# A change to a kernel

A Trainium2 kernel in raw Bass. Each change is traced through the code before it is run; then its result is given, and at the end why.

## The inputs

From the reference program:

~~~python
D_MODEL = 1024
BATCH = 1
SEQ = 1024
DEPTH = 1
D_RNN = D_MODEL
RNN_BLOCKS = 8
RNN_BLOCK_W = D_RNN // RNN_BLOCKS
CONV_RNN = 4
RG_LRU_C = 8.0
DIFF_HEADS = 4
DIFF_HEAD_DIM = 64
DIFF_QK = DIFF_HEADS * 2 * DIFF_HEAD_DIM
DIFF_WIDTH = DIFF_HEADS * 2 * DIFF_HEAD_DIM
FOX_HEADS = 8
FOX_HEAD_DIM = 64
FOX_WIDTH = FOX_HEADS * FOX_HEAD_DIM
N_BUCKETS = 32
MAX_EXACT = N_BUCKETS // 2
MAX_DISTANCE = 128
Q_BLOCK = 128
D_FF = ((8 * D_MODEL // 3 + 127) // 128) * 128
CONV_FFN = 3
N_BRANCH = 3
EPS = 1e-6
IN_WIDTHS = (D_RNN, D_RNN, DIFF_QK, DIFF_QK, DIFF_WIDTH, FOX_WIDTH, FOX_WIDTH, FOX_WIDTH, FOX_HEADS, N_BRANCH * D_MODEL)
N_IN = int(sum(IN_WIDTHS))
IN_SPLITS = tuple(int(v) for v in np.cumsum(IN_WIDTHS)[:-1])
MIX_WIDTH = 2 * D_MODEL
SSD_WIDTH = MIX_WIDTH // 2
SSD_HEAD_DIM = 64
SSD_HEADS = SSD_WIDTH // SSD_HEAD_DIM
SSD_GROUPS = 2
SSD_HEADS_PER_GROUP = SSD_HEADS // SSD_GROUPS
SSD_STATE = 128
SSD_CONV = 4
SSD_CHUNK = 128
HGRN_WIDTH = MIX_WIDTH // 4
def setup_inputs(seed=0):
    out = dict(first_inputs(seed))
    for name, value in second_inputs(seed + 1).items():
        if name != "x":
            out[name + "_2"] = value
    return out
def setup_inputs(seed=0):
    import zlib
    import numpy as np
    out = dict(_drawn_inputs(seed))
    spreads = {}
    factors = {'rg_b_r': 64.0,
     'rg_b_i': 55.795,
     'diff_lq1': 8.0,
     'diff_subln_g': 4.408,
     'gate_b': 8.0,
     'norm2_g': 4.648,
     'ffn_conv_b': 4.464,
     'ssd_d_2': 2.671}
    for name, (base, spread) in spreads.items():
        noise = np.random.default_rng([zlib.crc32(name.encode()), seed]).standard_normal(out[name].shape)
        drawn = base * np.exp(spread * noise) if base else spread * noise
        out[name] = __import__('jax').numpy.asarray(drawn.astype(out[name].dtype))
    for name, factor in factors.items():
        out[name] = (out[name] * factor).astype(out[name].dtype)
    return out
~~~

## The kernel

This version passes the check below. Parts that the changes do not touch are left out, as marked.

~~~python
from contextlib import ExitStack, contextmanager
import numpy as np
import concourse.bass as bass
from concourse import mybir
F32 = mybir.dt.float32
F32R = mybir.dt.float32r
BF16 = mybir.dt.bfloat16
BF16 = mybir.dt.bfloat16
I32 = mybir.dt.int32
ALU = mybir.AluOpType
ACT = mybir.ActivationFunctionType
AX = mybir.AxisListType
P = 128
SEQ = 1024
D = 1024
NB = SEQ // P
KD = D // P
HALF = 512
# ... lines 19 to 33 left out
    sem = Sems(core.pool)
# ... lines 35 to 40 left out
def sbuf(core, ctx, name, shape, dtype=F32):
    core.serial += 1
    tensor = ctx.enter_context(core.nc.sbuf_tensor(f"{name}_{core.serial}", shape, dtype))
    assert core.nc.sbuf_base <= core.limit, name
    return tensor
def psum(core, ctx, name, shape, dtype=F32):
    core.serial += 1
    return ctx.enter_context(core.nc.psum_tensor(f"{name}_{core.serial}", shape, dtype))
class WeightTiles:
    def __init__(self, core, ctx, sem, nk, width=P, name="w", slots=2, ready=True):
        self.sem, self.nk, self.width, self.name, self.slots, self.ready = sem, nk, width, name, slots, ready
        if name == "w":
            self.raw, self.high, self.low = ([tile_view(core.w_slots[part][s], nk, width) for s in range(slots)]
                                             for part in ("raw", "high", "low"))
        else:
            self.raw = [sbuf(core, ctx, f"{name}_raw{s}", [P, nk, width]) for s in range(slots)]
            self.high = [sbuf(core, ctx, f"{name}_high{s}", [P, nk, width], F32R) for s in range(slots)]
            self.low = [sbuf(core, ctx, f"{name}_low{s}", [P, nk, width], F32R) for s in range(slots)]
# ... lines 59 to 62 left out
    def open_pool(self, pool):
        for slot in range(self.slots):
            pool.sem_inc(self.s("raw_free", slot), 1 + self.ready)
            if self.ready:
                pool.sem_inc(self.s("low", slot), 1)
# ... lines 68 to 70 left out
    def load(self, sp, slot, turn, src, nk=None):
# ... lines 72 to 76 left out
        sp.dma_start(self.raw[slot][:, 0:nk, :], src.rearrange("(k p) n -> p k n", p=P)).then_inc(self.s("loaded", slot), 16)
    def split_high(self, act, slot, turn, nk=None):
# ... lines 79 to 83 left out
        act.activation(self.high[slot][:, 0:nk, :], self.raw[slot][:, 0:nk, :], ACT.Copy).then_inc(self.s("high", slot), 1)
    def split_low(self, pool, slot, turn, nk=None):
        nk = nk or self.nk
        if self.given(turn):
            return
        pool.wait_ge(self.s("high", slot), turn + (1 - self.ready))
        pool.tensor_tensor(self.low[slot][:, 0:nk, :], self.raw[slot][:, 0:nk, :], self.high[slot][:, 0:nk, :].bitcast(F32),
                           ALU.subtract).then_inc(self.s("low", slot), 1)
        pool.wait_ge(self.s("low", slot), turn + 1)
        pool.sem_inc(self.s("raw_free", slot), 1)
    def wait(self, pe, slot, turn):
        pe.wait_ge(self.s("low", slot), turn + 1)
    def multiply(self, pe, slot, out, high, low, nk=None, halves=False):
        nk = nk or self.nk
        for h in range(SEQ // HALF):
            cols = slice(h * HALF, (h + 1) * HALF)
# ... lines 100 to 107 left out
class Ahead:
    def __init__(self, core, sem, tiles, W=None, turns=(0, 0)):
        self.sem, self.tiles, self.W, self.turns = sem, tiles, W, turns
# ... lines 111 to 115 left out
        for slot, src in self.tiles:
# ... lines 117 to 120 left out
    def split_high(self, act, *slots):
        for slot, src in self.tiles:
            if slots and slot not in slots:
                continue
            raw, high, _ = self.views(slot, src)
# ... lines 126 to 129 left out
    def split_low(self, pool, *slots):
        for slot, src in self.tiles:
            if slots and slot not in slots:
                continue
            raw, high, low = self.views(slot, src)
            pool.wait_ge(self.sem(f"ahead_high{slot}"), 1)
            pool.tensor_tensor(low, raw, high.bitcast(F32), ALU.subtract)
def columns(w, *starts):
    return [(slot, w[:, at:at + P]) for slot, at in enumerate(starts)]
def stage_norm_to_channels(core, src_tile, gain_vec, src_dram=None, ahead=()):
    nc = core.nc
    AH, AL, ident = core.AH, core.AL, core.ident
    with stage(core) as (ctx, sem):
        A = Ahead(core, sem, ahead)
        gain = sbuf(core, ctx, "gain", [P, D])
        squares = sbuf(core, ctx, "squares", [P, 2, D])
        scaled = sbuf(core, ctx, "scaled", [P, 2, D])
        total = sbuf(core, ctx, "total", [P, NB])
        root = sbuf(core, ctx, "root", [P, NB])
        rstd = sbuf(core, ctx, "rstd", [P, NB])
        turned = psum(core, ctx, "turned", [P, 2, KD, P])
        with nc.Block() as block:
# ... lines 152 to 165 left out
            def _(act):
                def square(b):
                    if src_dram is not None:
                        act.wait_ge(sem(f"x_loaded{b}"), 16)
                    act.activation(squares[:, b % 2, :], src_tile[:, b, :], ACT.Square, accum_out=total[:, b:b + 1]).then_inc(sem("squared"), 1)
                    act.wait_ge(sem("squared"), b + 1)
                    act.activation(root[:, b:b + 1], total[:, b:b + 1], ACT.Sqrt, scale=1.0 / D, bias=core.eps[:, 0:1]).then_inc(sem("root"), 1)
# ... lines 173 to 178 left out
                    act.activation(AH[:, :, b * P:(b + 1) * P], turned[:, b % 2, :, :], ACT.Copy).then_inc(sem("high"), 1)
# ... lines 180 to 186 left out
                        pe.wait_ge(sem("scaled"), b + 1)
# ... lines 188 to 192 left out
            def _(dve):
                dve.sem_inc(sem("turned_free"), 2)
                dve.wait_ge(sem("gain_loaded"), 16)
                def scale(b):
                    dve.wait_ge(sem("root"), b + 1)
                    dve.reciprocal(rstd[:, b:b + 1], root[:, b:b + 1]).then_inc(sem("rstd"), 1)
                    dve.wait_ge(sem("rstd"), b + 1)
# ... lines 200 to 202 left out
                                             in1=gain[:, :], op0=ALU.mult, op1=ALU.mult).then_inc(sem("scaled"), 1)
# ... lines 204 to 208 left out
                    dve.wait_ge(sem("high"), b + 1)
# ... lines 210 to 224 left out
    core = Core(nc, io)
    core.serial = 0
    core.limit = nc.sbuf_top
    core.pool = [ctx.enter_context(nc.semaphore(f"stage_sem{i}")) for i in range(120)]
    core.ident = sbuf(core, ctx, "ident", [P, P])
    core.ones = sbuf(core, ctx, "ones", [P, P])
    core.eps = sbuf(core, ctx, "eps", [P, 1])
    core.w_at = nc.sbuf_base
    core.w_slots = {part: [sbuf(core, ctx, f"w_{part}{s}", [P, D], dtype) for s in range(2)]
                    for part, dtype in (("raw", F32), ("high", F32R), ("low", F32R))}
    core.act_at = nc.sbuf_base
    core.AH = sbuf(core, ctx, "act_high", [P, KD, SEQ], F32R)
    core.AL = sbuf(core, ctx, "act_low", [P, KD, SEQ], F32R)
    return core
def per_channel(vector, chunks=None):
# ... lines 240 to 251 left out
        self.sem, self.name = sem, name
# ... lines 253 to 283 left out
def stage_rnn(core, ahead):
    nc, io = core.nc, core.io
    w_in = io["w_in"][0]
    AH, AL, YH, YL = core.AH, core.AL, core.YH, core.YL
    with stage(core) as (ctx, sem):
# ... lines 289 to 297 left out
        xc, G, R, I, A, Q, Hs = (sbuf(core, ctx, n, [P, SEQ]) for n in ("xc", "gelu", "r", "i", "a", "q", "h"))
# ... lines 299 to 301 left out
        with nc.Block() as block:
# ... lines 303 to 317 left out
            def _(pool):
                W.open_pool(pool)
                def turn(n):
                    for slot in range(2):
                        W.split_low(pool, slot, n)
                first_then_loop(pool, KD, turn)
                nxt.split_low(pool)
# ... lines 325 to 344 left out
            def _(act):
# ... lines 346 to 350 left out
                def chunk(n, more):
                    act.wait_ge(W.s("used", 0), n + 2)
                    act.wait_ge(sem("xc_free"), n + 1)
                    act.activation(xc[:, :], flat(pX), ACT.Identity, scale=taps[:, 3, bass.ds(n, 1)],
# ... lines 355 to 360 left out
                    act.wait_ge(sem("yl"), n + 1)
# ... lines 362 to 370 left out
                    act.activation(A[:, :], R[:, :], ACT.Exp, scale=rate[:, 0, bass.ds(n, 1)]).then_inc(sem("a"), 1)
                    act.activation(R[:, :], R[:, :], ACT.Tanh, scale=rate[:, 1, bass.ds(n, 1)]).then_inc(sem("tanh"), 1)
                    act.wait_ge(sem("one_minus_a2"), n + 1)
                    act.activation(Q[:, :], Q[:, :], ACT.Sqrt).then_inc(sem("root"), 1)
                    act.wait_ge(sem("y"), n + 1)
                    act.activation(YH[:, bass.ds(n, 1), :].squeeze(1), G[:, :], ACT.Copy).then_inc(sem("yh"), 1)
                over_loop(act, KD, chunk)
            @block.vector
# ... lines 379 to 385 stand in the diff
                SP_.on_dve(dve, minus_a[:, :], soft[:, :])
                dve.wait_ge(SP_.s("out"), 1)
                dve.tensor_scalar(rate[:, 0, :], soft[:, :], -8.0, None, ALU.mult).then_inc(sem("rate"), 1)
                dve.tensor_scalar(rate[:, 1, :], soft[:, :], 8.0, None, ALU.mult).then_inc(sem("rate"), 1)
                with dve.Fori(0, KD) as n:
                    x = flat(pX)
# ... lines 392 to 408 left out
                    dve.wait_ge(sem("root"), n + 1)
# ... lines 410 to 417 left out
                    dve.tensor_tensor(YL[:, bass.ds(n, 1), :].squeeze(1), G[:, :], YH[:, bass.ds(n, 1), :].squeeze(1).bitcast(F32),
                                      ALU.subtract).then_inc(sem("yl"), 1)
# ... lines 420 to 422 left out
def stage_branches(core, parts, ahead, part_in=None, part_out=None):
    nc, io = core.nc, core.io
    w_in = io["w_in"][0]
    AH, AL, YH, YL = core.AH, core.AL, core.YH, core.YL
    NP = len(parts)
    with stage(core) as (ctx, sem):
# ... lines 429 to 436 left out
        with nc.Block() as block:
            @block.sync
            def _(sp):
                for j, (g, _, _, _) in enumerate(parts):
                    sp.dma_start(gate_b[:, j, :], per_channel(io["gate_b"][0, g])).then_inc(sem("gate_b"), 16)
                def load(n):
# ... lines 443 to 445 left out
                    if part_in is not None:
                        sp.wait_ge(sem("other_free"), n + 1)
                        sp.dma_start(other[:, :], part_in.rearrange("n p s -> (n p) s")[bass.ds(n * P, P), :]).then_inc(sem("other"), 16)
                def store(n):
                    if part_out is not None:
# ... lines 451 to 459 left out
                if part_out is not None:
# ... lines 461 to 523 left out
def stage_rows(core, XH, XL, nk, w, acc, whole=None, load_acc=None, add=True):
    nc = core.nc
    G = ROWS_K
    NG = nk // G
    with stage(core) as (ctx, sem):
        W = WeightTiles(core, ctx, sem, G, HALF)
        out = psum(core, ctx, "rows", [P, NB, HALF])
        tiles = [(half, kg) for half in range(2) for kg in range(NG)]
        with nc.Block() as block:
# ... lines 533 to 551 left out
            def _(pe):
                W.open_pe(pe)
                for t, (half, kg) in enumerate(tiles):
                    W.wait(pe, t % 2, t // 2)
                    for b in range(NB):
                        if half and kg == 0:
                            pe.wait_ge(sem("added"), b + 1)
                        steps = slice(b * P, (b + 1) * P)
                        for k in range(G):
                            kk = kg * G + k
# ... lines 562 to 570 left out
            def _(dve):
# ... lines 572 to 577 left out
                for half in range(2):
                    cols = slice(half * HALF, (half + 1) * HALF)
# ... lines 580 to 586 left out
                            dve.tensor_tensor(acc[:, b, cols], acc[:, b, cols], out[:, b, :], ALU.add).then_inc(sem("added"), 1)
                        else:
                            dve.tensor_copy(acc[:, b, cols], out[:, b, :]).then_inc(sem("added"), 1)
BUCKETS, MAX_DIST = 32, 128
LINE = SEQ + P
def bucket_edges():
    half = BUCKETS // 2
# ... lines 594 to 596 left out
    first = [int(np.argmax(of == b)) for b in range(BUCKETS)]
    return np.array([[a, b] for a, b in zip(first, first[1:] + [SEQ])], np.float32)
def stage_attention_tables(core, ahead):
    nc, io = core.nc, core.io
    AH, AL = core.AH, core.AL
    NH = 4
    with stage(core) as (ctx, sem):
# ... lines 604 to 615 left out
        with nc.Block() as block:
# ... lines 617 to 648 left out
            def _(pe):
# ... lines 650 to 652 left out
                for h in range(NH):
                    pe.wait_ge(sem("line"), h + 1)
                    for j in range(3):
                        cols = slice(j * HALF, min((j + 1) * HALF, LINE))
# ... lines 657 to 691 left out
def stage_attention(core, kind, q_at, k_at, v_at, y0, ahead):
    nc, io = core.nc, core.io
    w_in = io["w_in"][0]
    AH, AL, YH, YL, ident = core.AH, core.AL, core.YH, core.YL, core.ident
# ... lines 696 to 705 left out
    with stage(core) as (ctx, sem):
# ... lines 707 to 713 left out
        S = sbuf(core, ctx, "scores", [P, 2, 2, SEQ])
# ... lines 715 to 717 left out
        low = sbuf(core, ctx, "low", [P, NB, 2])
        total = sbuf(core, ctx, "total", [P, NB, 2])
# ... lines 720 to 734 left out
        with nc.Block() as block:
            @block.sync
            def _(sp):
# ... lines 738 to 743 left out
                def turn(h):
# ... lines 745 to 747 left out
                    if diff:
                        src = core.lines.rearrange("h p y -> h (p y)")[bass.ds(h, 1), P - 1:P - 1 + P * (LINE - 1)]
                        sp.dma_start(bias[:, 0, :], src.rearrange("a (p y) -> (a p) y", p=P)[:, 0:SEQ]).then_inc(sem("bias"), 16)
                    else:
                        src = core.neg_c.rearrange("(h c) s -> h (c s)", c=2)[bass.ds(h, 1), :]
# ... lines 753 to 774 left out
            def _(pe):
                W.open_pe(pe)
                for t in range(4):
                    WV.wait(pe, t % 2, t // 2)
                    for b in range(NB):
                        for k in range(2):
                            kk = 2 * t + k
# ... lines 782 to 797 left out
                def head(h, more):
# ... lines 799 to 827 left out
                                pe.wait_ge(sem("yl"), h * 2 + 1)
# ... lines 829 to 831 left out
                    def values(i):
                        b = order[i]
                        for c in range(2):
# ... lines 835 to 838 left out
                            cols = slice(0, P) if diff else slice(c * 64, (c + 1) * 64)
# ... lines 840 to 856 left out
                    for g in range(2):
                        for b in range(4):
                            last = pe.transpose(pT[g][:, b, :], OS[:, g * 4 + b, :], ident[:, :])
# ... lines 860 to 869 left out
            def _(act):
# ... lines 871 to 878 left out
                for b in range(0, NB, 2):
                    act.wait_ge(sem("v_psum"), b + 1)
                    act.activation(V[:, :, b, :], banks[b].rearrange("p (h d) -> p h d", d=P), ACT.Copy).then_inc(sem("v_act"), 1)
                def head(h, more):
                    for slot, tile, name in ((0, Q, "q"), (1, K, "k")):
                        scale = 0.125 * -1.0 if slot == 0 else 1.0
                        act.wait_ge(sem(f"half{slot}"), h + 1)
                        act.activation(tile[:, 0:HALF], pS[slot][:, 0, :], ACT.Copy, scale=scale).then_inc(sem(name), 1)
                        act.wait_ge(W.s("used", slot), h + 4)
                        act.activation(tile[:, HALF:SEQ], pS[slot][:, 1, :], ACT.Copy, scale=scale).then_inc(sem(name), 1)
# ... lines 889 to 901 left out
                    if diff:
                        act.wait_ge(sem("mean"), h + 1)
                        act.activation(norm[:, 1, :], norm[:, 0, :], ACT.Sqrt, scale=1.0 / P, bias=core.eps[:, 0:1]).then_inc(sem("norm_root"), 1)
                    for g in range(2):
                        act.wait_ge(sem("out_t"), h * 2 + g + 1)
                        act.activation(YH[:, bass.ds(h + y0, 1), g * HALF:(g + 1) * HALF].squeeze(1), flat(pT[g]), ACT.Copy,
                                       scale=gain[:, 0:1] if diff else 1.0).then_inc(sem("yh"), 1)
                def exps(h, i):
                    b = order[i]
                    for c in range(2):
                        tile = S[:, c, i % 2, 0:(b + 1) * P]
                        act.wait_ge(sem("reduced"), h * U + 2 * i + c + 2)
                        act.activation(tile, tile, ACT.Exp, scale=-1.0, bias=low[:, b, c:c + 1],
                                       accum_out=total[:, b, c:c + 1]).then_inc(sem("probs"), 1)
                def evacuate(h, i):
                    for n, (ii, c, g, count) in enumerate(groups):
# ... lines 918 to 922 left out
                        act.activation(PT[:, c, g * P:(g + count) * P], flat(pT[n % 3])[:, 0:count * P], ACT.Copy).then_inc(sem("ev_act"), 1)
                if diff:
                    act.wait_ge(sem("gain_scaled"), 1)
                over_loop(act, NH, head)
            @block.vector
            def _(dve):
# ... lines 929 to 935 stand in the diff
                    for j in range(2):
                        dve.tensor_tensor_reduce(lq[:, 2 * j, :], lq[:, 2 * j, :], lq[:, 2 * j + 1, :], 1.0, 0.0, ALU.mult, ALU.add,
                                                 lam[:, j:j + 1]).then_inc(sem("lam_sums"), 1)
                    dve.wait_ge(sem("lam_exp"), 1)
                    dve.tensor_tensor(lam[:, 0:1], lam[:, 3:4], lam[:, 2:3], ALU.subtract).then_inc(sem("lam"), 1)
                    dve.wait_ge(sem("lam"), 1)
# ... lines 942 to 953 left out
                with dve.Fori(0, NH) as h:
                    dve.wait_ge(sem("bias"), (h + 1) * 16)
                    def reduce(i):
                        b = order[i]
                        n = (b + 1) * P
                        for c in range(2):
# ... lines 960 to 964 left out
                            dve.tensor_tensor_reduce(S[:, c, i % 2, 0:n], flat(pS[c])[:, 0:n], table, 1.0, -NEG, ALU.add, ALU.min,
                                                     low[:, b, c:c + 1]).then_inc(sem("reduced"), 1)
# ... lines 967 to 974 left out
                    def take(i):
                        b = order[i]
                        dve.wait_ge(sem("probs"), h * U + 2 * i + 2)
                        dve.reciprocal(part[:, b, :], total[:, b, :]).then_inc(sem("part"), 1)
                        dve.wait_ge(sem("part"), h * NB + i + 1)
                        if diff:
# ... lines 981 to 989 left out
                            dve.tensor_tensor_reduce(OS[:, b, :], O[:, b, :], O[:, b, :], 1.0, 0.0, ALU.mult, ALU.add,
                                                     norm[:, 0, b:b + 1]).then_inc(sem("square"), 1)
# ... lines 992 to 1006 left out
                    if diff:
                        dve.wait_ge(sem("square"), (h + 1) * NB)
                        dve.sem_inc(sem("mean"), 1)
                        dve.wait_ge(sem("norm_root"), h + 1)
                        dve.reciprocal(norm[:, 2, :], norm[:, 1, :]).then_inc(sem("rstd"), 1)
                        dve.wait_ge(sem("rstd"), h + 1)
                        dve.tensor_tensor(OS[:, :, :], O[:, :, :], norm[:, 2, :].unsqueeze(2).to_broadcast([P, NB, P]), ALU.mult).then_inc(sem("o_scaled"), 1)
# ... lines 1014 to 1022 left out
                                                     op0=ALU.mult, op1=ALU.subtract).then_inc(sem("yl"), 1)
                        else:
                            dve.tensor_tensor(y, flat(pT[g]), yh, ALU.subtract).then_inc(sem("yl"), 1)
LAM_INIT = 0.8 - 0.6 * 1.0
D_FF = 2816
FCH = D_FF // P
def stage_ffn(core, X):
    nc, io = core.nc, core.io
    AH, AL = core.AH, core.AL
    up, down = io["ffn_up"][0], io["ffn_down"][0]
    G = 2
    NG = FCH // G
    with stage(core) as (ctx, sem):
# ... lines 1036 to 1046 left out
        with nc.Block() as block:
# ... lines 1048 to 1070 left out
            def _(pe):
# ... lines 1072 to 1077 left out
                def output(i):
                    V.wait(pe, 0, i)
                    pe.wait_ge(sem("f_low"), i * G + G)
                    for q in range(2 * NB):
                        b, half = q // 2, q % 2
                        pe.wait_ge(sem("added"), i * 2 * NB + q + 1)
# ... lines 1084 to 1127 left out
            def _(dve):
# ... lines 1129 to 1131 left out
                dve.sem_inc(sem("added"), 4)
                def add(i):
                    for q in range(2 * NB):
                        b, half = q // 2, q % 2
# ... lines 1136 to 1139 left out
                        cols = slice(half * HALF, (half + 1) * HALF)
                        dve.tensor_tensor(X[:, b, cols], X[:, b, cols], pD[:, q % 4, :], ALU.add).then_inc(sem("added"), 1)
# ... lines 1142 to 1173 left out
def stage_norm_time(core, X, gain, keep=None, residual=None, out=None):
    nc = core.nc
    with stage(core) as (ctx, sem):
        g = sbuf(core, ctx, "gain", [P, D])
        squares = sbuf(core, ctx, "squares", [P, 2, D])
        other = sbuf(core, ctx, "other", [P, NB, D]) if residual is not None else None
        stats = sbuf(core, ctx, "stats", [P, 3, NB])
# ... lines 1181 to 1195 left out
                    act.activation(squares[:, b % 2, :], X[:, b, :], ACT.Square, accum_out=stats[:, 0, b:b + 1]).then_inc(sem("squared"), 1)
                    act.wait_ge(sem("squared"), b + 1)
                    act.activation(stats[:, 1, b:b + 1], stats[:, 0, b:b + 1], ACT.Sqrt, scale=1.0 / D, bias=core.eps[:, 0:1]).then_inc(sem("root"), 1)
# ... lines 1199 to 1202 left out
                    dve.wait_ge(sem("root"), b + 1)
                    dve.reciprocal(stats[:, 2, b:b + 1], stats[:, 1, b:b + 1]).then_inc(sem("rstd"), 1)
                    dve.wait_ge(sem("rstd"), b + 1)
# ... lines 1206 to 1209 left out
                        dve.wait_ge(sem("scaled"), b + 1)
# ... lines 1211 to 1220 left out
    core.M = nc.alloc_sbuf_tensor_at("m_top", [P, KD, SEQ], F32, offset=nc.sbuf_top - 4 * KD * SEQ)
    with ExitStack() as ctx:
        core.YH = sbuf(core, ctx, "y_high", [P, KD, SEQ], F32R)
        core.yl_at = nc.sbuf_base
        core.YL = sbuf(core, ctx, "y_low", [P, KD, SEQ], F32R)
# ... lines 1226 to 1229 left out
        stage_branches(core, [(1, w_diff, 4, 0), (2, w_fox, 4, 4)], columns(w_in, 0, D), part_out=core.m_part)
# ... lines 1231 to 1233 left out
        X = sbuf(core, ctx, "x", [P, NB, D])
        stage_rows(core, core.AH, core.AL, KD, w_out, X, whole=core.M, load_acc=io["x"][0])
# ... lines 1236 to 1243 left out
GH = 8
# ... lines 1245 to 1247 left out
        self.core, self.at, self.end = core, (start + 31) // 32 * 32, start + size
# ... lines 1249 to 1256 left out
def flat2(t):
    return t[:, :, :].rearrange("p a b -> p (a b)")
def stage_ssd_project(core, XBC, ZT, dtN, acN):
    nc, io = core.nc, core.io
    w_in = io["w_in_2"][0]
    AH, AL = core.AH, core.AL
# ... lines 1263 to 1268 left out
        before = sbuf(core, ctx, "before", [P, P])
# ... lines 1270 to 1304 left out
                                   pattern=[[1, P]], channel_multiplier=-1).then_inc(sem("before"), 1)
# ... lines 1306 to 1327 left out
                pe.wait_ge(sem("before"), 1)
# ... lines 1329 to 1406 left out
def stage_ssd_chunks(core, XBC, ZT, dtN, acN, ahead):
    nc, io = core.nc, core.io
    with stage(core) as (ctx, sem):
# ... lines 1410 to 1451 left out
        with nc.Block() as block:
            @block.sync
            def _(sp):
# ... lines 1455 to 1458 left out
                def prepare(g, c, it, s, turn):
                    sp.wait_ge(sem("seg"), it + 1)
                    sp.wait_ge(sem("small"), it + 1)
                    src = core.acum[bass.ds(c, 1), g * GH:(g + 1) * GH, :].squeeze(0)
# ... lines 1463 to 1517 left out
            def _(pe):
                ident = core.ident
# ... lines 1520 to 1524 left out
                def prepare(g, c, it, s, turn):
# ... lines 1526 to 1529 left out
                    for j in range(4):
                        last = pe.transpose(pX[:, j, :], XS[s][:, j, :], ident[:, :])
# ... lines 1532 to 1534 left out
                    pe.transpose(pB[:, :], BS[s][:, :], ident[:, :]).then_inc(sem("b_turned"), 1)
                    pe.matmul(pC[:, :], BS[s][:, :], CS[s][:, :], start=True, stop=True).then_inc(sem("scores"), 1)
                def finish(g, c, it, s, turn):
# ... lines 1538 to 1551 left out
                    for j in range(4):
                        last = pe.transpose(pT[s][:, j, :], yv[:, j, :], ident[:, :])
# ... lines 1554 to 1556 left out
            def _(dve):
# ... lines 1558 to 1560 left out
                wide = lambda t: t.unsqueeze(2).to_broadcast([P, GH, 64])
                def prepare(g, c, it, s, turn):
# ... lines 1563 to 1566 left out
                    dve.tensor_tensor(small[s][:, 0, :], acB[s][:, :, P - 1], ac_c, ALU.subtract).then_inc(sem("to_end"), 1)
                    dve.tensor_tensor(E[s][:, :, :], acB[s][:, :, :], ac_c.unsqueeze(2).to_broadcast([P, GH, P]), ALU.subtract).then_inc(sem("seg"), 1)
# ... lines 1569 to 1571 left out
                def decays(g, c, it, s, turn):
                    dve.wait_ge(sem("decay"), it + 1)
                    dve.wait_ge(sem("scores"), it + 3)
                    dve.tensor_tensor(E[s][:, :, :], E[s][:, :, :], pC[:, :].unsqueeze(1).to_broadcast([P, GH, P]), ALU.mult).then_inc(sem("mt"), 1)
# ... lines 1576 to 1594 left out
                        dve.wait_ge(sem("pyo"), NB * g + 2)
                    dve.memset(ST[:, :, :], 0.0).then_inc(sem("cleared"), 1)
                    dve.wait_ge(sem("cleared"), g + 1)
                loops(dve, prepare, finish, clear, decays)
def stage_mix_rows(core, src, chunks, per_group, gain, high, low, w, acc, ahead=(), factor=None, add=True):
    nc = core.nc
    NG = chunks // per_group
# ... lines 1602 to 1617 stand in the diff
                sp.dma_start(gains[:, :], per_channel(gain)).then_inc(sem("gains"), 16)
                for t, (half, kt) in enumerate(tiles):
                    W.load(sp, t % 2, t // 2, rows_tiles(w, chunks)[t])
                nxt.load(sp)
# ... lines 1622 to 1732 stand in the diff
    s, l = np.arange(P)[:, None], np.arange(P)[None, :]
    out = [s == l]
    for v in range(LEVELS):
        m = 1 << v
        out.append((s // (2 * m) == l // (2 * m)) & (s % (2 * m) < m) & (l % (2 * m) >= m))
    return np.ascontiguousarray(np.stack(out, 1).astype(np.int32))
def stage_hgrn(core, O, SG, ahead):
    nc, io = core.nc, core.io
    w_in = io["w_in_2"][0]
    with stage(core) as (ctx, sem):
# ... lines 1743 to 1746 left out
        X = [sbuf(core, ctx, f"x{s}", [P, SEQ]) for s in range(2)]
# ... lines 1748 to 1755 left out
        pblocks = lambda t: flat2(t).rearrange("p (c t) -> p c t", t=P)
# ... lines 1757 to 1761 left out
        def middle(v):
            m = 1 << v
            r = CU[:, :].rearrange("p (n two m) -> p n two m", two=2, m=m)
            return r[:, :, 0, m - 1:m].to_broadcast([P, SEQ // (2 * m), m])
        with nc.Block() as block:
# ... lines 1767 to 1775 left out
            def _(pool):
# ... lines 1777 to 1781 left out
                def turn(h):
                    for j in range(4):
                        W.split_low(pool, j % 2, h * 2 + j // 2)
                    for v in range(LEVELS):
# ... lines 1786 to 1788 left out
                        pool.tensor_tensor(halves(X[s], v)[0], halves(Kt, v)[0], halves(Dc[s], v)[0], ALU.mult).then_inc(sem("left"), 1)
                first_then_loop(pool, HG_H, turn)
                nxt.split_low(pool)
            @block.tensor
            def _(pe):
                W.open_pe(pe)
                pe.sem_inc(sem("level_done"), 2)
                ident = core.ident
                with pe.Fori(0, HG_H) as h:
# ... lines 1798 to 1805 left out
                    for c in range(NB):
                        last = pe.transpose(pblocks(pp[0])[:, c, :], blocks(VT)[:, c, :], ident[:, :])
# ... lines 1808 to 1823 left out
                            last.then_inc(sem("added"), 1)
# ... lines 1825 to 1923 left out
                        dve.wait_ge(sem("added"), h + 1)
# ... lines 1925 to 1963 left out
def two_pi_parts():
    first = 6.28125
# ... lines 1966 to 1969 left out
        self.engine, self.sem, self.count = engine, sem, 0
# ... lines 1971 to 1983 left out
def stage_s5_tables(core, T):
    nc, io = core.nc, core.io
    w_in = io["w_in_2"][0]
    with stage(core) as (ctx, sem):
# ... lines 1988 to 2005 left out
        with nc.Block() as block:
            @block.sync
            def _(sp):
                two = lambda name: io[name][0].rearrange("(q r) p -> r p q", r=2)
                for r in range(2):
                    half = slice(r * S5_P, (r + 1) * S5_P)
# ... lines 2012 to 2113 left out
                def split(f, high, low):
                    done(dve.tensor_scalar(high, f, FINE, None, ALU.add))
                    done(dve.tensor_scalar(high, high, FINE, None, ALU.subtract))
                    done(dve.tensor_tensor(low, f, high, ALU.subtract))
# ... lines 2118 to 2191 left out
        R = T.AB[:, :, :, :, :].rearrange("p i q j h -> p i q (j h)")
# ... lines 2193 to 2408 left out
                        pe.wait_ge(sem("low"), S5_CH)
# ... lines 2410 to 2426 left out
                    act.activation(H[:, n, :], ub[:, n, :], ACT.Copy).then_inc(sem("high"), 1)
# ... lines 2428 to 2453 left out
                    dve.wait_ge(sem("high"), n + 1)
                    dve.tensor_tensor(L[:, n, :], ub[:, n, :], H[:, n, :].bitcast(F32), ALU.subtract).then_inc(sem("low"), 1)
# ... lines 2456 to 2469 left out
    core.limit = nc.sbuf_top - SIZE
# ... lines 2471 to 2475 left out
    X = sbuf(core, core.ctx, "mixed", [P, NB, D])
    core.limit = nc.sbuf_top - 3 * SIZE
    stage_mix_rows(core, O, S5_CH, S5_CH, io["s5_norm_w_2"][0], OH, OL, w_s5, X,
                   ahead=columns(w_in, F_AT, Q_AT), add=False)
    core.limit = nc.sbuf_top - 2 * SIZE
    stage_hgrn(core, O, SG, first_rows(w_hgrn, 4))
    core.limit = nc.sbuf_top - 3 * SIZE
# ... lines 2483 to 2525 left out
~~~

## The check

Each version is built for the chip and then run in the instruction-level simulator with its race detector on. The run must end, and the outputs must be finite and agree with the reference within bounds. A version can fail by a data race, a semaphore race, a deadlock, NaN or inf, wrong values, a read of memory that it has not written, or a refusal by the build. The simulator fills memory that was never written with NaN and refuses most reads of bytes that still belong to an earlier tile. The race detector takes semaphore waits and drains, with what follows from them, as order. Queue order serves between TensorE's matmuls and transposes, except in the row-tile case below; on another engine it does not order a compute instruction's write after an earlier compute instruction's read, whatever the distance. It also counts as data races, when nothing orders them, two engines on one PSUM bank and 32-partition quadrant, reads included; two matmuls from different row tiles of one tiling mode into one bank and quadrant; and two Pool instructions in which different Q7 cores both read or both write the same 16 partitions, the cores being counted from each operand's start partition. A wait on an engine's compute instruction covers its earlier compute instructions. Most reads of SBUF or PSUM bytes last written under another tensor's name are refused, padding included.

## Change 1, to the kernel above

~~~diff
--- before.py
+++ after.py
@@ -379,7 +379,7 @@
             def _(dve):
                 dve.sem_inc(sem("px_free"), 1)
                 dve.sem_inc(sem("xc_free"), 1)
-                dve.sem_inc(sem("yl"), 1)
+                dve.sem_inc(sem("yl"), 2)
                 dve.wait_ge(sem("small"), 128)
                 dve.tensor_scalar(minus_a[:, :], bias[:, 3, :], -1.0, None, ALU.mult).then_inc(sem("minus_a"), 1)
                 dve.wait_ge(sem("minus_a"), 1)
@@ -929,7 +929,7 @@
                 dve.sem_inc(sem("bias_free"), 1)
                 dve.sem_inc(sem("reduced"), 1)
                 dve.sem_inc(sem("ev_dve"), 1)
-                dve.sem_inc(sem("yl"), 1)
+                dve.sem_inc(sem("yl"), 2)
                 dve.sem_inc(sem("o_taken"), 2)
                 if diff:
                     dve.wait_ge(sem("lq"), 64)
@@ -1602,16 +1602,22 @@
     KT = ROWS_K
     NK = chunks // KT
     tiles = [(half, kt) for half in range(2) for kt in range(NK)]
+    spans = [(half, g) for half in range(2) for g in range(NG)]
     with stage(core) as (ctx, sem):
         W = WeightTiles(core, ctx, sem, KT, HALF)
         nxt = Ahead(core, sem, ahead, W, (NK, NK))
         sq = [sbuf(core, ctx, f"sq{s}", [P, SEQ]) for s in range(2)]
-        diag = sbuf(core, ctx, "diag", [P, NB, P])
+        total = [sq[g] if per_group == 1 and g < 2 else sbuf(core, ctx, f"total{g}", [P, SEQ]) for g in range(NG)]
         gains = sbuf(core, ctx, "gains", [P, chunks])
         stats = sbuf(core, ctx, "stats", [P, 3, NG, NB])
         out = psum(core, ctx, "rows", [P, NB, HALF])
-        sums = out[:, 0, 0:chunks * NB].rearrange("p (k b) -> p k b", b=NB)
-        spread = [out[:, 2 * s + 4:2 * s + 6, :] for s in range(2)]
+        sums = out[:, NB - 1, 0:NG * NB].rearrange("p (g b) -> p g b", b=NB)
+        first = lambda k: k % per_group == 0
+        def pieces(t):
+            half, kt = tiles[t]
+            if per_group >= KT:
+                return [(b, [kt * KT + k for k in range(KT)]) for b in range(NB)]
+            return [(b, [kt * KT + k]) for k in range(KT) for b in range(NB)]
         with nc.Block() as block:
             @block.sync
             def _(sp):
@@ -1622,111 +1628,123 @@
             @block.gpsimd
             def _(pool):
                 W.open_pool(pool)
-                for k in range(1, chunks, 2):
-                    pool.wait_ge(sem("high"), k + 1)
-                    pool.tensor_tensor(low[:, k, :], src[:, k, :], high[:, k, :].bitcast(F32), ALU.subtract).then_inc(sem("low1"), 1)
+                for k in range(chunks):
+                    if not first(k):
+                        pool.wait_ge(sem("squared"), k + 1)
+                        if not first(k - 1):
+                            pool.wait_ge(sem("added_up"), k - k // per_group - 1)
+                        g = k // per_group
+                        pool.tensor_tensor(total[g][:, :], total[g][:, :], sq[k % 2][:, :], ALU.add).then_inc(sem("added_up"), 1)
                 for t in range(len(tiles)):
                     W.split_low(pool, t % 2, t // 2)
                 nxt.split_low(pool)
             @block.tensor
             def _(pe):
                 W.open_pe(pe)
-                for k in range(chunks):
-                    pe.wait_ge(sem(f"squared{k % 2}"), k // 2 + 1)
-                    for b in range(NB):
-                        last = pe.matmul(sums[:, k, b:b + 1], sq[k % 2][:, b * P:(b + 1) * P], core.ones[:, 0:1], start=True, stop=True)
+                def squares():
+                    pe.wait_ge(sem("squared"), chunks)
+                    if per_group > 1:
+                        pe.wait_ge(sem("added_up"), chunks - NG)
+                    for g in range(NG):
+                        for b in range(NB):
+                            last = pe.matmul(sums[:, g, b:b + 1], total[g][:, b * P:(b + 1) * P], core.ones[:, 0:1], start=True, stop=True)
                     last.then_inc(sem("summed"), 1)
-                for g in range(NG):
-                    pe.wait_ge(sem("diag"), g + 1)
-                    if g >= 2:
-                        pe.wait_ge(sem("scaled"), (g - 1) * per_group)
-                    for h in range(2):
-                        last = pe.matmul(spread[g % 2][:, h, :], core.ones[:, :], flat2(diag)[:, h * HALF:(h + 1) * HALF], start=True, stop=True)
-                    last.then_inc(sem("spread"), 1)
+                if per_group == 1:
+                    squares()
                 for t, (half, kt) in enumerate(tiles):
                     W.wait(pe, t % 2, t // 2)
-                    for b in range(NB):
-                        if half and kt == 0:
-                            pe.wait_ge(sem("added"), b + 1)
-                        if t == 0 and b == 4:
-                            pe.wait_ge(sem("scaled"), chunks)
-                        for k in range(KT):
-                            kk = kt * KT + k
+                    for b, ks in pieces(t):
+                        g = ks[0] // per_group
+                        opens = ks[0] % per_group == 0
+                        closes = (ks[-1] + 1) % per_group == 0
+                        span = half * NG + g
+                        if opens and span:
+                            pe.wait_ge(sem("added"), (span - 1) * NB + b + 1)
+                        if t == 0 and b == NB - 1 and ks[0] == 0:
+                            if per_group > 1:
+                                squares()
+                            pe.wait_ge(sem("total"), 1)
+                        for kk in ks:
                             if b == 0 and half == 0:
-                                pe.wait_ge(sem(f"low{kk % 2}"), kk // 2 + 1)
+                                pe.wait_ge(sem("low"), kk + 1)
                             for i, (x, v) in enumerate(((high, W.high), (low, W.high), (high, W.low))):
-                                last = pe.matmul(out[:, b, :], x[:, kk, b * P:(b + 1) * P], v[t % 2][:, k, :],
-                                                 start=(kk == 0 and i == 0), stop=(kk == chunks - 1 and i == 2))
-                        if kt == NK - 1 and b < NB - 1:
+                                last = pe.matmul(out[:, b, :], x[:, kk, b * P:(b + 1) * P], v[t % 2][:, kk % KT, :],
+                                                 start=(kk % per_group == 0 and i == 0), stop=((kk + 1) % per_group == 0 and i == 2))
+                        if closes and not (ks[-1] % KT == KT - 1 and b == NB - 1):
                             last.then_inc(sem("out"), 1)
                     last.then_inc(W.s("used", t % 2), 1)
             @block.scalar
             def _(act):
-                for k in range(0, chunks, 2):
-                    if k:
-                        act.wait_ge(sem("summed"), k - 1)
-                    act.activation(sq[0][:, :], src[:, k, :], ACT.Square).then_inc(sem("squared0"), 1)
-                act.wait_ge(sem("total"), NG)
+                def square(k):
+                    if first(k):
+                        act.activation(total[k // per_group][:, :], src[:, k, :], ACT.Square).then_inc(sem("squared"), 1)
+                    else:
+                        if k >= 2 and not first(k - 2):
+                            act.wait_ge(sem("added_up"), (k - 2) - (k - 2) // per_group)
+                        act.activation(sq[k % 2][:, :], src[:, k, :], ACT.Square).then_inc(sem("squared"), 1)
+                def split(k):
+                    if factor is not None:
+                        act.wait_ge(sem("factored"), k + 1)
+                    act.activation(high[:, k, :], src[:, k, :], ACT.Copy, scale=gains[:, k:k + 1]).then_inc(sem("high"), 1)
+                if per_group == 1:
+                    for k in range(chunks):
+                        square(k)
+                act.wait_ge(sem("gains"), 16)
+                for k in range(2):
+                    split(k)
+                if per_group > 1:
+                    for k in range(chunks):
+                        square(k)
+                for k in range(2, 4):
+                    split(k)
+                act.wait_ge(sem("total"), 1)
                 act.activation(stats[:, 1, :, :], stats[:, 0, :, :], ACT.Sqrt, scale=1.0 / (per_group * P),
                                bias=core.eps[:, 0:1]).then_inc(sem("root"), 1)
-                for k in range(chunks):
-                    act.wait_ge(sem("result"), k + 1)
-                    act.activation(high[:, k, :], src[:, k, :], ACT.Copy).then_inc(sem("high"), 1)
+                for k in range(4, chunks):
+                    split(k)
                 for t in range(len(tiles)):
                     W.split_high(act, t % 2, t // 2)
                 nxt.split_high(act)
             @block.vector
             def _(dve):
-                for k in range(1, chunks, 2):
-                    if k > 1:
-                        dve.wait_ge(sem("summed"), k - 1)
-                    dve.tensor_tensor(sq[1][:, :], src[:, k, :], src[:, k, :], ALU.mult).then_inc(sem("squared1"), 1)
-                dve.wait_ge(sem("summed"), chunks)
-                for g in range(NG):
-                    dve.tensor_reduce(stats[:, 0, g, :], sums[:, g * per_group:(g + 1) * per_group, :].rearrange("p k b -> p b k"),
-                                      AX.X, ALU.add).then_inc(sem("total"), 1)
-                dve.wait_ge(sem("root"), 1)
-                dve.reciprocal(stats[:, 2, :, :], stats[:, 1, :, :]).then_inc(sem("rstd"), 1)
+                if factor is not None:
+                    for k in range(chunks):
+                        dve.wait_ge(sem("squared"), k + 1)
+                        dve.tensor_tensor(src[:, k, :], src[:, k, :], factor[:, k, :], ALU.mult).then_inc(sem("factored"), 1)
+                dve.wait_ge(sem("gains"), 16)
+                def split_low(k):
+                    dve.wait_ge(sem("squared"), k + 1)
+                    dve.wait_ge(sem("high"), k + 1)
+                    dve.scalar_tensor_tensor(out=low[:, k, :], in0=src[:, k, :], scalar=gains[:, k:k + 1], in1=high[:, k, :].bitcast(F32),
+                                             op0=ALU.mult, op1=ALU.subtract).then_inc(sem("low"), 1)
+                def rstd():
+                    dve.wait_ge(sem("summed"), 1)
+                    dve.tensor_copy(stats[:, 0, :, :], sums).then_inc(sem("total"), 1)
+                    dve.wait_ge(sem("root"), 1)
+                    dve.reciprocal(stats[:, 2, :, :], stats[:, 1, :, :]).then_inc(sem("rstd"), 1)
+                for k in range(4):
+                    split_low(k)
+                rstd()
+                for k in range(4, chunks):
+                    split_low(k)
                 dve.wait_ge(sem("rstd"), 1)
-                dve.wait_ge(sem("gains"), 16)
-                def spread_out(g):
-                    if g:
-                        dve.wait_ge(sem("spread"), g)
-                    dve.tensor_tensor(diag[:, :, :], core.ident[:, :].unsqueeze(1).to_broadcast([P, NB, P]),
-                                      stats[:, 2, g, :].unsqueeze(2).to_broadcast([P, NB, P]), ALU.mult).then_inc(sem("diag"), 1)
-                def split_low(k):
-                    if k % 2 == 0:
-                        dve.wait_ge(sem("high"), k + 1)
-                        dve.tensor_tensor(low[:, k, :], src[:, k, :], high[:, k, :].bitcast(F32), ALU.subtract).then_inc(sem("low0"), 1)
-                spread_out(0)
-                for k in range(chunks):
-                    g = k // per_group
-                    if k % per_group == 0:
-                        if g + 1 < NG:
-                            spread_out(g + 1)
-                        dve.wait_ge(sem("spread"), g + 1)
-                    dve.scalar_tensor_tensor(out=src[:, k, :], in0=src[:, k, :], scalar=gains[:, k:k + 1], in1=flat2(spread[g % 2]),
-                                             op0=ALU.mult, op1=ALU.mult).then_inc(sem("scaled"), 1)
-                    dve.wait_ge(sem("scaled"), k + 1)
-                    if factor is not None:
-                        dve.tensor_tensor(src[:, k, :], src[:, k, :], factor[:, k, :], ALU.mult).then_inc(sem("result"), 1)
-                    else:
-                        dve.sem_inc(sem("result"), 1)
-                    if k:
-                        split_low(k - 1)
-                split_low(chunks - 1)
-                for half in range(2):
+                outs = 0
+                for half, g in spans:
                     cols = slice(half * HALF, (half + 1) * HALF)
+                    kt = (g * per_group + per_group - 1) // KT
+                    t = half * NK + kt
+                    ends_tile = (g * per_group + per_group) % KT == 0
                     for b in range(NB):
-                        t = half * NK + NK - 1
-                        if b < NB - 1:
-                            dve.wait_ge(sem("out"), half * (NB - 1) + b + 1)
+                        if b < NB - 1 or not ends_tile:
+                            outs += 1
+                            dve.wait_ge(sem("out"), outs)
                         else:
                             dve.wait_ge(W.s("used", t % 2), t // 2 + 2)
-                        if add:
-                            dve.tensor_tensor(acc[:, b, cols], acc[:, b, cols], out[:, b, :], ALU.add).then_inc(sem("added"), 1)
+                        if add or g:
+                            dve.scalar_tensor_tensor(out=acc[:, b, cols], in0=out[:, b, :], scalar=stats[:, 2, g, b:b + 1], in1=acc[:, b, cols],
+                                                     op0=ALU.mult, op1=ALU.add).then_inc(sem("added"), 1)
                         else:
-                            dve.tensor_copy(acc[:, b, cols], out[:, b, :]).then_inc(sem("added"), 1)
+                            dve.tensor_scalar(acc[:, b, cols], out[:, b, :], stats[:, 2, g, b:b + 1], None, ALU.mult).then_inc(sem("added"), 1)
 HG_H = 4
 LEVELS = 7
 def level_masks():
~~~

### Trace

1. The hunks in order.
 - `stage_rnn`, DVE: the opening credit of `sem("yl")` goes from 1 to 2.
 - `stage_attention`, DVE: the same credit goes from 1 to 2.
 - `stage_mix_rows`, allocation: `diag` and the spread views go; `total[g]` arrives (aliasing `sq[g]` when `per_group == 1` and g < 2); `sums` moves from bank 0 to bank 7 of `out`; `pieces` and `spans` are new.
 - Pool: odd low splits go; sums of squares into `total[g]` arrive, counted by `added_up`.
 - PE: `squares()`, one accumulation group per norm group, waits on `added`, `total`, `low`.
 - ACT: all squares and all high splits, with the gain as `scale`.
 - DVE: factor multiply, all low splits, `rstd`, then a drain scaled by `stats[:, 2, g, b:b+1]`.

2. Tile size in `stage_mix_rows`. The shared weight slots are `[P, D]`, so a view of `[KT, 512]` gives KT = 2. The s5 call has `per_group = chunks`, NG = 1. The other calls are left out; `per_group` 4 of 8 and 1 of 4 serve as trial shapes.

3. Squares, per_group 4, chunks 8. ACT writes `total[0]` at k=0, `sq[1]` at k=1, `sq[0]` at k=2. At k=3 it waits `added_up` 1, the Pool read of `sq[1]` from k=1. At k=5 it waits for 3, the read from k=3. At k=6 no wait is written, but `sq[0]` was last read by addition 2, covered by the wait for 3. At k=7 it waits 5-1 = 4, additions k=1,2,3,5. Pool at k=2 waits 1 and at k=6 waits 4, so each in-place add follows the former. PE waits 8-2 = 6. The counts agree.

4. Can the start deadlock? For `per_group > 1` PE reaches `squares()` inside t=0 at b=7, after `W.wait(pe, 0, 0)`. ACT splits weights only after waiting `total`, which follows `squares()`. The line `pool.sem_inc(self.s("low", slot), 1)` under `self.ready` opens `low` at 1, and `wait` asks `turn + 1` = 1, so turn 0 needs no split in this stage. Before b=7 PE needs `low` 1 and 2; DVE gives these after `high` 1, 2 and `squared` 1, 2. ACT splits 0 and 1, squares all, splits 2 and 3, then waits `total`. DVE does its four low splits, waits `summed`, copies. No cycle. With `factor` and `per_group > 1`, split(0) would wait `factored` before any square; whether such a call exists is left out. With `per_group == 1` the squares come first and the order is sound.

5. Bank 7. PE writes `sums` there, DVE copies it and increments `total`, and PE waits `total` 1 before its first product into b=7 (`ks[0] == 0`). The later `start=True` clears the bits of bank 7 only after the sums were read. Columns of `sums` are complete single matmuls, so the clearing of bits by each, as the Trainium skill's PSUM page describes, costs no partial sum.

6. Drain, per_group 1, chunks 4. PE in t=0 does k=0 over b=0..7 (8 `out`), then k=1: at b it waits `added` ≥ b+1, and gives 7 `out`, the eighth closing through `used`. DVE: g=0 has `ends_tile` false, so 8 `out`; g=1 takes 7 and then `used` at t//2+2. Next, g=2 is t=1, first span wait (2-1)*8+b+1. The last span, half 1 g=3, index 7, waits 48+b+1. Counts meet. For one group of 4 chunks, t=1 gives 7 `out` and then `used`, again matching.

7. The running `acc` read on DVE. At g=1 it reads what g=0 wrote on the same engine; the VectorE page says queue order alone does not make that safe. The `out` wait follows PE's `added` wait for that same b, so the earlier write is complete. Operands: one PSUM input `out`, `acc` and the `[P,1]` scalar in SBUF, legal by the one-PSUM-input rule.

8. Low splits. `src` is rewritten by the factor multiply, after `squared` k+1; ACT's split waits `factored` k+1, DVE's split waits `high` k+1, which covers it. PE waits `low` kk+1. Both engines wait `gains` 16. `stats[:, 2]` is behind `rstd`. Space: 4 KiB of `diag` leave, 4 or 8 KiB arrive; the total cannot be formed.

9. Attention's `yl`. Two increments per head. PE waits `h * 2 + 1`; with credit 1 that means 2h completions, with credit 2 only 2h-1, so at h=1 the g=1 residual of head 0, a DVE read of `pT[1]`, is no longer covered. Does another wait cover it? Probability transposes need ACT's exps, which wait `reduced` ≥ h*U+2i+c+2, an instruction of DVE's head h, queued after head h-1's `yl`. If PE waits on `probs` before the first write to `pT`, this closes; that line is left out. Not certain either way.

10. The RNN's `yl`. DVE increments once per trip, at `tensor_tensor(YL[n], G, YH[n])`. ACT waits `act.wait_ge(sem("yl"), n + 1)`. Credit 1: n=1 needs 2, so YL of trip 0 is done. Credit 2: n=0 needs 1, has 2; n=1 needs 2, already met with no YL done; n=7 needs 8, met by six YLs, trips 0 to 5, while trip 6 may still be reading. The guard has slipped by one trip.

11. What does it protect? `G` is one `[P, SEQ]` buffer named "gelu", not indexed by n. ACT copies `G` to `YH` after `y`, and DVE then reads `G` and `YH` for YL. ACT goes straight to the next trip.

12. Do ACT's other waits at n=1 cover YL of trip 0? `W.s("used", 0)` comes from PE, fed by weights and `px_free`. `xc_free` n+1 also has one credit, so it names a DVE release of trip 0; where that release stands is left out, but `xc` is a different buffer and is needed only before the scan. Nothing printed between the `xc` write and the `yl` wait orders ACT after DVE's YL; lines 355 to 360 are left out. A wait there on trip 1's DVE work would cover it, but then the printed `yl` wait would serve no purpose. ACT's own `YH` copy precedes YL rather than following it.

13. So ACT's next write of `G` meets DVE's read of `G` with no printed order. `YL` and `YH` are indexed by n and do not collide.

14. Weighing: the mix rewrite closes on its counts, its riskiest access being bank 7, held by the `total` wait. The loosened RNN credit leaves the single `G` buffer exposed from trip 1 on, and this stage runs ahead of the mix stage. Attention's loosened credit may be covered by `probs`. The forecast is a data race on `G`, with the hidden lines as the remaining doubt.

Verdict before the run: it fails with a data race (chance of passing: 13 in 100).

### Result

The version failed with a data race.

~~~text
RaceCondition: Single-core race (core 0)
WRITE(gelu_100) without proper synchronization with prior op READ(gelu_100) which is DVE instruction #926, but this WRITE is only synchronized with DVE instructions through #925.
Prior Instruction I-5168 : DVE TensorTensor out=[dt.float32r@y_low_21_set:R[DVE_tmp_5175][[8192, 128], [1, 1024]]] in=[dt.float32@gelu_100_set:[[1024, 128], [1, 1024]], dt.float32@y_high_20_set:R[DVE_tmp_5173][[8192, 128], [1, 1024]]] op=AluOpType.subtract  update:S[stage_sem32]++1
Current Instruction I-5023 : ACT Activation wait:S[stage_sem32]>=R[Activation_tmp_5002] out=[dt.float32@gelu_100_set:[[1024, 128], [1, 1024]]] in=[dt.float32@pg_111_set:[[1024, 128], [1, 1024]], 0, 1, 0] func=ActivationFunctionType.Gelu_apprx_tanh  update:S[stage_sem21]++1
~~~

## Trying a fix

Steps 10 to 13 found it. `stage_sem32` is `sem("yl")`: ACT's Gelu write I-5023 to `gelu_100` waits on it, synchronized through DVE #925, one short of the subtract I-5168, #926. The RNN credit needs 1; step 9's attention credit has the same slip.

~~~diff
--- before.py
+++ after.py
@@ -380,5 +380,5 @@
                 dve.sem_inc(sem("px_free"), 1)
                 dve.sem_inc(sem("xc_free"), 1)
-                dve.sem_inc(sem("yl"), 2)
+                dve.sem_inc(sem("yl"), 1)
                 dve.wait_ge(sem("small"), 128)
                 dve.tensor_scalar(minus_a[:, :], bias[:, 3, :], -1.0, None, ALU.mult).then_inc(sem("minus_a"), 1)
@@ -930,5 +930,5 @@
                 dve.sem_inc(sem("reduced"), 1)
                 dve.sem_inc(sem("ev_dve"), 1)
-                dve.sem_inc(sem("yl"), 2)
+                dve.sem_inc(sem("yl"), 1)
                 dve.sem_inc(sem("o_taken"), 2)
                 if diff:
~~~

With one credit, ACT's wait for `n + 1` counts n finished residuals, so the last read of `G` is covered; attention's wait for `h * 2 + 1` again counts both residuals of each earlier head. Neither opening wait can block. The rewritten mix stage has not been reached yet: a call with `factor` and `per_group > 1`, which would deadlock, remains the doubt, though its printed counts agree. Chance of passing: 86 in 100.

The patched version passed the check.

The passing run confirms the RNN credit and shows that the mix rewrite fits in space and ends with its actual calls, though it was not run on a chip. The patch cures the fault by restoring the previous order, no more; it gives up the loosened credit in both stages. Attention's hunk was never tested alone, so the run does not prove it necessary.

## Why change 1 failed

A wait protects a single buffer only if its count, less the opening credit, reaches the last reader's increment or one from which the end of that read follows. With credit 1, `act.wait_ge(sem("yl"), n + 1)` needs n subtracts, and that protected `G` before the change.

A chip is exposed too: the Trainium skill's architecture page says engines run in parallel and unsynced access to the same memory is a real hazard, so `YL` could take the next trip's values. Not run on a chip.

The trace in hindsight. The forecast was right, and by the true cause: step 10 decided it, counting the loosened credit, and step 11 named the single `G`.

One slip changed nothing: step 1 calls `squares()` one accumulation group per norm group, but each of its matmuls has `start=True, stop=True`, so every column, one per g and b, is a group of its own, as step 5 says.

Step 11's next write of `G` and step 12's search for another cover rested on left-out lines. The message settles both: no hidden wait covered the subtract. Steps 2 and 6 used an assumed KT and trial shapes; the mix rewrite stands unchanged in the patched version, so it passes the check as the calls use it. On step 9's attention credit, the message names only the RNN pair, and the patched version restores both credits.

To carry over. When a change raises a semaphore's opening credit, recount which trip's increment each wait then needs, and check whether the guarded buffer has more than one copy; with a single buffer and a count that was exact before, one extra credit leaves the previous trip's read unprotected, unless something else, such as another wait or an explicit drain, orders it before the write.
